# A change to a kernel

A Trainium2 kernel in Tile. Each change is traced through the code before it is run; then its result is given, and at the end why.

## The inputs

From the reference program:

~~~python
D_MODEL = 2048
BATCH = 1
SEQ = 256
DEPTH = 1
PLE_DIM = 256
N_HEADS = 16
HEAD_DIM = 128
D_ATTN = N_HEADS * HEAD_DIM
D_RNN = ((4 * D_MODEL // 3 + 255) // 256) * 256
N_RNN_BLOCKS = 16
RNN_BLOCK = D_RNN // N_RNN_BLOCKS
CONV_WIDTH = 4
LRU_C = 8.0
D_FF = ((8 * D_MODEL + 3 * 256 - 1) // (3 * 256)) * 256
Q_BLOCK = 128
EPS = 1e-6
IN_WIDTHS = (D_RNN, D_RNN, D_ATTN, D_ATTN, D_ATTN, D_MODEL, D_MODEL)
D_IN = sum(IN_WIDTHS)
IN_SPLIT_POINTS = tuple(int(v) for v in np.cumsum(IN_WIDTHS)[:-1])
DEPTH_2 = 2
D_MIX = D_MODEL
A_HEADS = 4
A_HEAD_DIM = 128
A_QK_HALF = A_HEAD_DIM // 2
D_A = A_HEADS * A_HEAD_DIM
B_HEADS = 8
B_HEAD_DIM = 128
D_B = B_HEADS * B_HEAD_DIM
DILATED_PATTERNS = ((128, 1), (512, 4), (2048, 16))
D_C = D_MIX - D_A - D_B
CONV_WIDTH_2 = 31
BLOCK = 128
N_BUCKETS = 32
MAX_DISTANCE = 2048
N_ATTN_HEADS = A_HEADS + B_HEADS
ALPHA = (2 * DEPTH_2) ** 0.25
BETA = (8 * DEPTH_2) ** -0.25
EPS_2 = 1e-5
D_IN_2 = sum(IN_SIZES)
def setup_inputs(seed=0):
    out = dict(first_inputs(seed))
    for name, value in second_inputs(seed + 1).items():
        if name != "x":
            out[name + "_2"] = value
    return out
def setup_inputs(seed=0):
    import zlib
    import numpy as np
    out = dict(_drawn_inputs(seed))
    spreads = {}
    factors = {'g_mix': 5.259,
     'b_rg_a': 8.0,
     'b_rg_x': 8.0,
     'q_gain': 8.0,
     'k_gain': 8.0,
     'g_ffn': 4.262,
     'g_ple': 27.907,
     'diff_lambda_2': 6.755,
     'diff_head_gain_2': 43.367,
     'conv_b_2': 8.0,
     'conv_ln_g_2': 41.856,
     'conv_ln_b_2': 38.124}
    for name, (base, spread) in spreads.items():
        noise = np.random.default_rng([zlib.crc32(name.encode()), seed]).standard_normal(out[name].shape)
        drawn = base * np.exp(spread * noise) if base else spread * noise
        out[name] = __import__('jax').numpy.asarray(drawn.astype(out[name].dtype))
    for name, factor in factors.items():
        out[name] = (out[name] * factor).astype(out[name].dtype)
    return out
~~~

## The kernel

This version passes the check below. Parts that the changes do not touch are left out, as marked.

~~~python
import math
from collections import deque
from contextlib import ExitStack, nullcontext
import numpy as np
import concourse.bass as bass
from concourse import mybir
from concourse._compat import with_exitstack
F32 = mybir.dt.float32
F32R = mybir.dt.float32r
AF = mybir.ActivationFunctionType
OP = mybir.AluOpType
AX = mybir.AxisListType
T = 256
D = 2048
KD = D // 128
D_RNN = 2816
KR = D_RNN // 128
RNN_BLOCK = 176
H1 = 16
D_FF = 5632
KF = D_FF // 128
EPS = 1e-6
EPS_2 = 1e-5
LRU_C = 8.0
DEPTH_2 = 2
A_H, B_H = 4, 8
TAPS = 31
ALPHA = (2 * DEPTH_2) ** 0.25
N_BUCKETS = 32
MAX_DISTANCE = 2048
NEG = -1e30
G = 8
LA = 3
WARM = 8
N_CHUNKS = 7852
NT = -(-N_CHUNKS // G)
COL_XR, COL_GR, COL_Q, COL_K, COL_V, COL_GA, COL_GB = 0, 22, 44, 60, 76, 92, 108
C2_AQ, C2_AK, C2_AV, C2_AG = 0, 4, 8, 12
C2_BQ, C2_BK, C2_BV, C2_BG = 16, 24, 32, 40
C2_CU, C2_CGLU, C2_CG = 48, 52, 56
VW = 512
VEC = {}
def _vec_layout():
    at = 0
    for name, n in (
        ("g_mix", KD), ("conv_w", 4 * KR), ("conv_b", KR), ("b_rg_a", KR), ("b_rg_x", KR),
        ("lru_lambda", KR), ("q_gain", 1), ("k_gain", 1), ("g_ffn", KD), ("g_ple", KD),
        ("head_gain0", 1), ("head_gain1", 1), ("dw0", 4 * TAPS), ("dw1", 4 * TAPS),
        ("cb0", 4), ("cb1", 4), ("clg0", 4), ("clg1", 4), ("clb0", 4), ("clb1", 4),
        ("ln0", 2 * KD), ("ln1", 2 * KD), ("lam0", 256), ("lam1", 256),
    ):
        VEC[name] = (at, n)
        at += n
    return at
NV = _vec_layout()
def rg_span(m):
    lo = (m * 128) // RNN_BLOCK * RNN_BLOCK
    hi = min(((m * 128 + 127) // RNN_BLOCK + 1) * RNN_BLOCK, D_RNN)
    return range(lo // 128, (hi - 1) // 128 + 1)
@with_exitstack
def hybrid_kernel(ctx, tc, wst, xin, pin, vec, cst, relb, onehot, out, order):
    nc = tc.nc
    V, S, PE = nc.vector, nc.scalar, nc.tensor
    fix = ctx.enter_context(tc.tile_pool(name="fix", bufs=1))
    pool = ctx.enter_context(tc.tile_pool(name="pool", bufs=1))
    wp = ctx.enter_context(tc.tile_pool(name="wp", bufs=1))
    ps = ctx.enter_context(tc.tile_pool(name="ps", bufs=1, space=bass.MemoryType.PSUM))
    dram = ctx.enter_context(tc.tile_pool(name="dram", bufs=1, space=bass.MemoryType.DRAM))
    ctx.enter_context(tc.manual_schedule(engines={mybir.EngineType.PE}))
    SETS = {AF.Ln: "natural_log_exp_and_others", AF.Exp: "natural_log_exp_and_others",
            AF.Sigmoid: "sigmoid_and_others", AF.Tanh: "sigmoid_and_others",
            AF.Silu: "silu_and_others", AF.Sqrt: "sqrt_and_others",
            AF.Gelu_apprx_tanh: "gelu_apprx_tanh_and_others"}
    epoch = {"set": None, "ins": []}
    after = mybir.DependencyInfo(mybir.DependencyClass.NoSync, mybir.DependencyReason.DATA)
    def act(o, i, func, **kw):
        if func not in SETS:
            return S.activation(o, i, func, **kw)
        if SETS[func] != epoch["set"]:
            p = S.preload_act_table_set(SETS[func]).ins
            for q in epoch["ins"]:
                tc.add_manual_dep(p, q.name, after, reason="table order")
            epoch["set"], epoch["ins"] = SETS[func], [p]
        r = S.activation(o, i, func, **kw)
        tc.add_manual_dep(r.ins, epoch["ins"][0].name, after, reason="table order")
        epoch["ins"].append(r.ins)
        return r
    uid = [0]
    def nm(s):
        uid[0] += 1
        return f"{s}_{uid[0]}"
    def ct(dt=F32, cols=256):
        return pool.tile([128, cols], dt, name=nm("c"), tag="c", bufs=95)
    def wt(cols=384):
        return pool.tile([128, cols], F32, name=nm("w"), tag="w", bufs=11)
    def st(cols=2):
        return pool.tile([128, cols], F32, name=nm("s"), tag="s", bufs=24)
    def pm(cols=256):
        return ps.tile([128, cols], F32, name=nm("pm"), tag="mm", bufs=4)
    def pa(cols=512):
        return ps.tile([128, cols], F32, name=nm("pa"), tag="at", bufs=2)
    def pst(cols=512):
        return ps.tile([128, cols], F32, name=nm("pst"), tag="st", bufs=2)
    x = fix.tile([128, KD, T], F32, name="x")
    sv = fix.tile([128, NV], F32, name="sv")
    cs = fix.tile([128, 640], F32, name="cs")
    gm = fix.tile([128, KD], F32, name="gm")
    nc.sync.dma_start(gm, vec[:, 0:KD])
    ident = cs[:, 0:128]
    negtri = cs[:, 128:256]
    maskneg = cs[:, 256:640]
    onesD = fix.tile([128, 128], F32, name="onesD")
    ones5 = fix.tile([128, 128], F32, name="ones5")
    ones1 = fix.tile([128, 128], F32, name="ones1")
    negones = fix.tile([128, 128], F32, name="negones")
    e6 = fix.tile([128, 1], F32, name="e6")
    e5 = fix.tile([128, 1], F32, name="e5")
    one = fix.tile([128, 1], F32, name="one")
    for t, val in ((onesD, 1.0 / D), (ones5, 1.0 / 512), (ones1, 1.0 / 128), (negones, -1.0),
                   (e6, EPS), (e5, EPS_2), (one, 1.0)):
        V.memset(t, val)
    eps_t = {EPS: e6, EPS_2: e5}
    def vcol(name, j=0):
        at, n = VEC[name]
        assert j < n
        return sv[:, at + j:at + j + 1]
    hi_t, lo_t = {}, {}
    state = {"prep": LA + 1}
    def prep(t):
        raw = wp.tile([128, G * 128], F32, name=nm("raw"), tag="raw", bufs=LA + 2)
        mid = G * 64 if t < 2 else 0
        if mid:
            nc.sync.dma_start(raw[:, :mid], wst[t, :, :mid])
            nc.sync.dma_start(x[:, 2 * t:2 * t + 2], xin[:, 2 * t:2 * t + 2])
        nc.sync.dma_start(raw[:, mid:], wst[t, :, mid:])
        if not mid and t < KD // 2:
            nc.sync.dma_start(x[:, 2 * t:2 * t + 2], xin[:, 2 * t:2 * t + 2])
        h = wp.tile([128, G * 128], F32R, name=nm("whi"), tag="whi", bufs=LA + 1)
        lo = wp.tile([128, G * 128], F32R, name=nm("wlo"), tag="wlo", bufs=LA + 1)
        n = 2 if t < 2 else 1
        for j in range(n):
            s = slice(j * G * 128 // n, (j + 1) * G * 128 // n)
            with tc.high_priority() if t >= KD // 2 else nullcontext():
                act(h[:, s], raw[:, s], AF.Copy)
                V.tensor_tensor(lo[:, s], raw[:, s], h[:, s].bitcast(F32), op=OP.subtract)
        hi_t[t], lo_t[t] = h, lo
    def wnext(key, kr, mc, n=1):
        i = len(order)
        t, c = divmod(i, G)
        assert c + n <= G
        while state["prep"] <= min(t + LA, NT - 1):
            prep(state["prep"])
            state["prep"] += 1
        for j in range(n):
            order.append((key, kr, mc + j))
        for old in [o for o in hi_t if o < t]:
            del hi_t[old], lo_t[old]
        s = slice(c * 128, (c + n) * 128)
        return hi_t[t][:, s], lo_t[t][:, s]
    def mm3(o, w, a, first, last):
        wh, wl = w
        ah, al = a
        PE.matmul(o, wh, ah, start=first, stop=False)
        PE.matmul(o, wh, al, start=False, stop=False)
        PE.matmul(o, wl, ah, start=False, stop=last)
    sides = deque()
    def nothing():
        pass
    def side(n=1):
        for _ in range(n):
            if sides:
                sides.popleft()()
    def flush():
        while sides:
            sides.popleft()()
    def proj(key, mc, ops, krs=None, cols=256, hooks={}, o=None):
        o = pm(cols) if o is None else o
        krs = list(krs if krs is not None else range(len(ops)))
        for j, (kr, a) in enumerate(zip(krs, ops)):
            if j in hooks:
                hooks[j]()
            mm3(o, wnext(key, kr, mc), a, j == 0, j == len(ops) - 1)
        return o
    def proj4(keys, ops, cols=256, hooks={}):
        os = [pm(cols) if j < 3 else pa(cols) for j in range(len(keys))]
        n = KD
        ws = [wnext(key, 0, mc) for key, mc in keys]
        for j in range(3):
            for o, w in zip(os, ws):
                PE.matmul(o, w[j // 2], ops[0][j % 2], start=j == 0, stop=False)
        for kr in range(1, n - 2):
            if kr in hooks:
                hooks[kr]()
            for o, (key, mc) in zip(os, keys):
                mm3(o, wnext(key, kr, mc), ops[kr], False, False)
        for o, (key, mc) in zip(os, keys):
            for kr in range(n - 2, n):
                mm3(o, wnext(key, kr, mc), ops[kr], False, kr == n - 1)
        return os
    def vproj(key, mc, ops, scale_cols, sides_between=True):
        os = [pm(512) for _ in range(2)]
        for kr, (ah, al) in enumerate(ops):
            wh, wl = wnext(key, kr, mc, 4)
            first, last = kr == 0, kr == len(ops) - 1
            for b, o in enumerate(os):
                tb = slice(b * 128, (b + 1) * 128)
                PE.matmul(o, ah[:, tb], wh, start=first, stop=False)
                PE.matmul(o, ah[:, tb], wl, start=False, stop=False)
                PE.matmul(o, al[:, tb], wh, start=False, stop=last)
            if sides_between and kr % 4 == 3:
                side()
        v = []
        for b, o in enumerate(os):
            row = []
            for j in range(2):
                t = ct()
                src = o[:, j * 256:(j + 1) * 256]
                if scale_cols is None:
                    act(t, src, AF.Copy)
                else:
                    act(t, src, AF.Copy, scale=scale_cols[:, b:b + 1])
                row += [t[:, 0:128], t[:, 128:256]]
            v.append(row)
        return v
    def split(src):
        h, lo = ct(F32R), ct(F32R)
        act(h, src, AF.Copy)
        V.tensor_tensor(lo, src, h.bitcast(F32), op=OP.subtract)
        return h, lo
    def split_g(src, gcol):
        h, lo = ct(F32R), ct(F32R)
        act(h, src, AF.Copy, scale=gcol)
        V.scalar_tensor_tensor(lo, src, gcol, h.bitcast(F32), op0=OP.mult, op1=OP.subtract)
        return h, lo
    def rsqrt(ms, eps, mk):
        y0, s = mk(), mk()
        act(y0, ms, AF.Ln, bias=eps_t[eps])
        act(y0, y0, AF.Exp, scale=-0.5)
        epoch["ins"].append(act(s, y0, AF.Square).ins)
        act(y0, y0, AF.Copy, scale=-0.5)
        V.scalar_tensor_tensor(s, ms, eps, s, op0=OP.add, op1=OP.mult)
        V.scalar_tensor_tensor(y0, s, -3.0, y0, op0=OP.add, op1=OP.mult)
        return y0
    def add_sq(acc, src, first, E=V):
        if first:
            return act(acc, src, AF.Square)
        t = ct()
        r = act(t, src, AF.Square)
        E.tensor_tensor(acc, acc, t, op=OP.add)
        return r
    def rms_scale(acc):
        p = pst()
        PE.matmul(p[:, :256], onesD, acc, start=True, stop=True)
        return rsqrt(p[:, :256], EPS, ct)
    warm = pa()
    for j in range(WARM):
        PE.matmul(warm[:, 0:128], ones5, onesD, start=True, stop=True)
    ops, acc, behind = [], ct(), []
    def first_ops(k):
        h, lo = ct(F32R), ct(F32R)
        if k % 2:
            V.tensor_scalar(h, x[:, k], gm[:, k:k + 1], None, op0=OP.mult)
        else:
            with tc.high_priority() if k == 0 else nullcontext():
                act(h, x[:, k], AF.Copy, scale=gm[:, k:k + 1])
        r = V.scalar_tensor_tensor(lo, x[:, k], gm[:, k:k + 1], h.bitcast(F32), op0=OP.mult, op1=OP.subtract)
        ops.append((h, lo))
        behind[:] = [r, add_sq(acc, x[:, k], k == 0, nc.gpsimd)]
    for t in range(LA + 1):
        prep(t)
        first_ops(2 * t)
        first_ops(2 * t + 1)
    rr = {}
    def late_loads():
        nc.sync.dma_start(sv, vec)
    def more_ops():
        k = len(ops)
        first_ops(k)
        first_ops(k + 1)
    def token_scale():
        with tc.high_priority():
            rr["R"] = rms_scale(acc)
        pc = pst()
        for b in range(2):
            PE.matmul(pc[:, 2 * b:2 * b + 2], acc[:, b * 128:(b + 1) * 128], onesD[:, 0:2], start=True, stop=True)
        rr["Rc"] = rsqrt(pc[:, 0:4:2], EPS, st)
    first4 = proj4([("w_in", COL_XR), ("w_in", COL_GR), ("w_in", COL_XR + 1), ("w_in", COL_GR + 1)], ops,
                   hooks={3: more_ops, 5: more_ops, 7: more_ops, 9: more_ops, 10: late_loads})
    for j, o in enumerate(first4):
        t = first4[j] = ct()
        with tc.high_priority():
            V.tensor_copy(t, o) if j % 2 else act(t, o, AF.Copy)
    sp = pool.tile([128, KR], F32, name="sp")
    cneg = pool.tile([128, KR], F32, name="cneg")
    cpos = pool.tile([128, KR], F32, name="cpos")
    a0 = VEC["lru_lambda"][0]
    lam = sv[:, a0:a0 + KR]
    stack = ExitStack()
    for r in behind:
        stack.enter_context(tc.issue_after(r.ins))
    qscale = pool.tile([128, 1], F32, name="qscale")
    V.tensor_scalar(qscale, vcol("q_gain"), 1.0 / math.sqrt(128.0), None, op0=OP.mult)
    act(sp, lam, AF.Abs)
    act(sp, sp, AF.Exp, scale=-1.0)
    act(sp, sp, AF.Ln, bias=one)
    V.tensor_scalar(cpos, lam, -1.0, 0.0, op0=OP.mult, op1=OP.max)
    V.tensor_tensor(sp, sp, cpos, op=OP.add)
    V.tensor_scalar(cneg, sp, -LRU_C, None, op0=OP.mult)
    V.tensor_scalar(cpos, sp, LRU_C, None, op0=OP.mult)
    nlams, gcols = [], []
    for layer in range(DEPTH_2):
        lam_init = 0.8 - 0.6 * math.exp(-0.3 * layer)
        nlam, gcol = fix.tile([128, 1], F32, name=f"nlam{layer}"), fix.tile([128, 1], F32, name=f"gcol{layer}")
# ... lines 314 to 318 left out
        act(ls, ls, AF.Exp)
        V.tensor_tensor(nlam, ls[:, 1:2], ls[:, 0:1], op=OP.subtract)
        V.tensor_scalar(nlam, nlam, -lam_init, None, op0=OP.add)
        V.tensor_scalar(gcol, vcol(f"head_gain{layer}"), 1.0 - lam_init, None, op0=OP.mult)
        nlams.append(nlam)
        gcols.append(gcol)
    stack.close()
    xc, xcs, gr, rt, it, yr = {}, {}, {}, {}, {}, {}
    def xr_job(m):
        o = first4[2 * m] if m < 2 else first5 if m == 2 else proj("w_in", COL_XR + m, ops)
        R = rr["R"]
        pad = wt(259)
        V.memset(pad[:, 0:3], 0.0)
        with tc.high_priority():
            V.tensor_tensor(pad[:, 3:259], o, R, op=OP.mult)
        c = ct()
        V.tensor_scalar(c, pad[:, 0:256], vcol("conv_w", m), vcol("conv_b", m), op0=OP.mult, op1=OP.add)
        for k in range(1, 4):
            V.scalar_tensor_tensor(c, pad[:, k:k + 256], vcol("conv_w", k * KR + m), c, op0=OP.mult, op1=OP.add)
        xc[m], xcs[m] = c, split(c)
    def gr_job(m):
        o = first4[2 * m + 1] if m < 2 else proj("w_in", COL_GR + m, ops)
        R = rr["R"]
        gr[m] = ct()
        with tc.high_priority():
            V.tensor_tensor(gr[m], o, R, op=OP.mult)
    def rg_job(m):
        span = rg_span(m)
        both = pm(512)
        for j, (key, d) in enumerate((("rg_a", rt), ("rg_x", it))):
            proj(key, m, [xcs[k] for k in span], span, o=both[:, j * 256:(j + 1) * 256])
            d[m] = ct()
        with tc.high_priority():
            for j, d in enumerate((rt, it)):
                act(d[m], both[:, j * 256:(j + 1) * 256], AF.Copy)
        for k in [k for k in xcs if all(k not in rg_span(mm) for mm in range(m + 1, KR))]:
            del xcs[k]
    at = {}
    def lru(ms):
        tt = {}
        def sig(ms):
            for m in ms:
                act(rt[m], rt[m], AF.Sigmoid, bias=vcol("b_rg_a", m))
                act(it[m], it[m], AF.Sigmoid, bias=vcol("b_rg_x", m))
        def tanh():
            for m in ms:
                tt[m] = ct()
                act(tt[m], rt[m], AF.Tanh, scale=cpos[:, m:m + 1])
                nc.gpsimd.tensor_tensor(it[m], it[m], xc.pop(m), op=OP.mult)
        def decay():
            for m in ms:
                act(rt[m], rt[m], AF.Exp, scale=cneg[:, m:m + 1])
                s = ct()
                act(s, rt[m], AF.Square)
                V.scalar_tensor_tensor(tt[m], s, 1.0, tt[m], op0=OP.add, op1=OP.mult)
        def gelu():
            for m in ms:
                act(gr[m], gr[m], AF.Gelu_apprx_tanh)
        def root():
            for m in ms:
                act(tt[m], tt[m], AF.Sqrt)
                nc.gpsimd.tensor_tensor(it[m], it[m], tt[m], op=OP.mult)
        def scan(ms):
            for m in ms:
                V.tensor_tensor_scan(tt[m], rt[m], it[m], initial=0.0, op0=OP.mult, op1=OP.add)
                V.tensor_tensor(gr[m], gr[m], tt[m], op=OP.mult)
                yr[m] = split(gr[m])
                del gr[m], rt[m], it[m], tt[m]
        h = (len(ms) + 1) // 2
        sides.extend([lambda: sig(ms[:h]), lambda: sig(ms[h:]), tanh, decay, gelu, root,
                      lambda: scan(ms[:h]), lambda: scan(ms[h:])])
    ready, batch = 0, []
    first5 = proj("w_in", COL_XR + 2, ops, hooks={8: token_scale})
    for m in range(KR):
        xr_job(m)
        side()
        gr_job(m)
        side()
        while ready < KR and rg_span(ready)[-1] <= m - min(2 if m < 4 else 1, KR - 1 - m):
            rg_job(ready)
            side()
            batch.append(ready)
            ready += 1
            if len(batch) == 4 or ready == KR:
                lru(tuple(batch))
                batch = []
    assert ready == KR
    R, Rc = rr["R"], rr["Rc"]
    nc.sync.dma_start(cs, cst[:, :640])
    gates = {}
    def gate_job(m, col):
        o = proj("w_in", col + m, ops)
        t = ct()
        with tc.high_priority():
            V.tensor_tensor(t, o, R, op=OP.mult)
        gates[m] = t
    for m in range(KD):
        gate_job(m, COL_GA)
        side()
    flush()
    for m in range(KD):
        act(gates[m], gates[m], AF.Sigmoid)
    yrl = [yr.pop(m) for m in range(KR)]
    for m in range(KD):
        o = proj("w_rnn_out", m, yrl)
        V.tensor_tensor(gates[m], o, gates[m], op=OP.mult)
    mixr = dict(gates)
    gates.clear()
    del yrl
    def head_norm(src, gcol):
        s = ct()
        act(s, src, AF.Square)
        p = pst()
        PE.matmul(p[:, :256], ones1, s, start=True, stop=True)
        return p
    def head_job(col, gcol):
        o = proj("w_in", col, ops)
        q = ct()
        with tc.high_priority():
            V.tensor_tensor(q, o, R, op=OP.mult)
        s = ct()
        act(s, q, AF.Square)
        def fin():
            p = pst()
            PE.matmul(p[:, :256], ones1, s, start=True, stop=True)
            r = rsqrt(p[:, :256], EPS, ct)
            V.scalar_tensor_tensor(q, q, gcol, r, op0=OP.mult, op1=OP.mult)
        return q, fin
    yo = {}
    def stick_stages(h, q, k, v0, v1):
        d = {}
        def s1():
            p = pa()
            PE.matmul(p[:, 0:256], k[:, 0:128], q, start=True, stop=True)
            PE.matmul(p[:, 256:384], k[:, 128:256], q[:, 128:256], start=True, stop=True)
            z, t = wt(), wt()
            V.tensor_tensor(z, p[:, :384], maskneg, op=OP.add)
            act(t, z, AF.Abs)
            act(t, t, AF.Exp, scale=-1.0)
            act(t, t, AF.Ln, bias=one)
            V.scalar_tensor_tensor(t, z, 0.0, t, op0=OP.max, op1=OP.add)
            d["z"], d["t"] = z, t
        def s2():
            p = pa()
            t, z = d["t"], d["z"]
            PE.matmul(p[:, 0:256], negtri, t[:, 0:256], start=True, stop=False)
            PE.matmul(p[:, 128:256], negones, t[:, 256:384], start=False, stop=True)
            PE.matmul(p[:, 256:384], negtri, t[:, 256:384], start=True, stop=True)
            V.tensor_tensor(z, p[:, :384], z, op=OP.add)
            act(z, z, AF.Exp)
        def s3():
            p = pa()
            w = d["z"]
            PE.matmul(p[:, 0:256], v0, w[:, 0:256], start=True, stop=False)
            PE.matmul(p[:, 128:256], v1, w[:, 256:384], start=False, stop=True)
            yo[h] = split(p[:, 0:256])
            d.clear()
        return s1, s2, s3
    def interleave(stages, urgent=False):
        n = len(stages)
        k = len(stages[0])
        def step(i):
            for j in range(k - 1, -1, -1):
                if 0 <= i - 2 * j < n:
                    with tc.high_priority() if urgent else nullcontext():
                        stages[i - 2 * j][j]()
        return [lambda i=i: step(i) for i in range(n + 2 * (k - 1))]
    for g in range(4):
        qs, ks = [], []
        late = []
        for lst, col, gc in ((qs, COL_Q, qscale), (ks, COL_K, vcol("k_gain"))):
            for j in range(4):
                q, fin = head_job(col + 4 * g + j, gc)
                lst.append(q)
                side()
                late.append(fin)
                if len(late) > 1:
                    late.pop(0)()
        v = vproj("w_in", COL_V + 4 * g, ops, Rc)
        late.pop(0)()
        flush()
        sides.extend(interleave([stick_stages(4 * g + j, qs[j], ks[j], v[0][j], v[1][j]) for j in range(4)]))
    del qs, ks, v, q, fin
    for m in range(KD):
        gate_job(m, COL_GB)
        side()
    flush()
    for m in range(KD):
        act(gates[m], gates[m], AF.Sigmoid)
    del ops
    yol = [yo.pop(h) for h in range(H1)]
    mix = []
    for m in range(KD):
        o = proj("w_attn_out", m, yol)
        V.tensor_tensor(gates[m], o, gates[m], op=OP.mult)
        V.tensor_tensor(gates[m], gates[m], mixr[m], op=OP.add)
        mix.append(split(gates[m]))
    gates.clear()
    mixr.clear()
    del yol
    ops = []
    acc = ct()
    for m in range(KD):
        o = proj("w_o", m, mix)
        V.tensor_tensor(x[:, m], o, x[:, m], op=OP.add)
        ops.append(split_g(x[:, m], vcol("g_ffn", m)))
        add_sq(acc, x[:, m], m == 0)
    del mix
    R = None
    bias = pool.tile([128, A_H + B_H, 256], F32, name="bias")
    rows = dram.tile([A_H + B_H, 384], F32, name="rows")
    scratch = dram.tile([A_H + B_H, 128, 384], F32, name="scratch")
    rel_sb = pool.tile([N_BUCKETS, A_H + B_H], F32, name="rel_sb")
    oh = pool.tile([N_BUCKETS, 384], F32, name="oh", tag="w", bufs=11)
    nc.gpsimd.dma_start(rel_sb, relb)
    nc.gpsimd.dma_start(oh, onehot)
    lc = wt()
    nc.gpsimd.dma_start(lc[:A_H + B_H], cst[:A_H + B_H, 640:1024])
    def bias_build():
        p = pa()
        PE.matmul(p[:A_H + B_H, :384], rel_sb, oh, start=True, stop=True)
        V.tensor_tensor(lc[:A_H + B_H], p[:A_H + B_H, :384], lc[:A_H + B_H], op=OP.add)
        nc.gpsimd.dma_start(rows, lc[:A_H + B_H])
        nc.gpsimd.dma_start(scratch, bass.AP(tensor=rows.tensor, offset=rows.offset,
                                             ap=[[384, A_H + B_H], [0, 128], [1, 384]]))
        nc.gpsimd.dma_start(bias, bass.AP(tensor=scratch.tensor, offset=scratch.offset + 127,
                                          ap=[[383, 128], [128 * 384, A_H + B_H], [1, 256]]))
    sides.append(bias_build)
    half = KF // 2
    for hf in range(2):
        hid = []
        for f in range(half):
            m = hf * half + f
            og = proj("w_ffn_gu", m, ops)
            ou = proj("w_ffn_gu", KF + m, ops) if R is None else None
            R = R if ou is None else rms_scale(acc)
            s = ct()
            V.tensor_tensor(s, og, R, op=OP.mult)
            act(s, s, AF.Silu)
            side()
            ou = ou or proj("w_ffn_gu", KF + m, ops)
            V.tensor_tensor(s, ou, s, op=OP.mult)
            hid.append(split(s))
        if hf:
            ops2, acc = [], ct()
            del ops
            psplit = []
            for k in range(2):
                t = ct()
                nc.gpsimd.dma_start(t, pin[:, k])
                psplit.append(split(t))
        for m in range(KD):
            o = proj("w_ffn_down", m, hid, range(hf * half, (hf + 1) * half))
# ... lines 572 to 574 left out
            if hf:
                ops2.append(split_g(x[:, m], vcol("g_ple", m)))
                add_sq(acc, x[:, m], m == 0)
        del hid
    flush()
# ... lines 580 to 582 left out
    for m in range(KD):
# ... lines 584 to 586 left out
        if m % 2:
            for j in range(2):
                pp.append(ct())
                with tc.high_priority():
                    if m % 4 == 1:
                        V.tensor_copy(pp[-1], both[:, j * 256:(j + 1) * 256])
                    else:
                        act(pp[-1], both[:, j * 256:(j + 1) * 256], AF.Copy)
    R = rms_scale(acc)
    nops = []
    for m in range(KD):
        o = proj("w_ple_gate", m, ops)
        t = ct()
        V.tensor_tensor(t, o, R, op=OP.mult)
        act(t, t, AF.Sigmoid)
        V.tensor_tensor(t, t, pp[m], op=OP.mult)
        V.tensor_tensor(x[:, m], x[:, m], t, op=OP.add)
        nops.append(split(x[:, m]))
    ops = nops
    del nops, pp, psplit
    def softmax(p, h, scale):
        s = wt()
        b = bias[:, h]
        V.scalar_tensor_tensor(s[:, 0:256], p[:, 0:256], scale, b, op0=OP.mult, op1=OP.add)
        V.scalar_tensor_tensor(s[:, 256:384], p[:, 256:384], scale, b[:, 128:256], op0=OP.mult, op1=OP.add)
        mx, l = st(), st()
        V.reduce_max(mx[:, 0:1], s[:, 0:256], axis=AX.X)
        V.reduce_max(mx[:, 1:2], s[:, 256:384], axis=AX.X)
        V.tensor_scalar(mx, mx, -1.0, None, op0=OP.mult)
        act(s[:, 0:256], s[:, 0:256], AF.Exp, bias=mx[:, 0:1], accum_out=l[:, 0:1])
        act(s[:, 256:384], s[:, 256:384], AF.Exp, bias=mx[:, 1:2], accum_out=l[:, 1:2])
        V.reciprocal(l, l)
        return s, l
    def scale_rows(s, l):
        V.tensor_scalar(s[:, 0:256], s[:, 0:256], l[:, 0:1], None, op0=OP.mult)
        V.tensor_scalar(s[:, 256:384], s[:, 256:384], l[:, 1:2], None, op0=OP.mult)
    def scores(q, k, lo, hi):
        p = pa()
        PE.matmul(p[:, 0:256], q[lo:hi, 128:256], k[lo:hi, :], start=True, stop=True)
        PE.matmul(p[:, 256:384], q[lo:hi, 0:128], k[lo:hi, 0:128], start=True, stop=True)
        return p
    def transposed(s):
        p = pa()
        PE.transpose(p[:, 0:128], s[:, 256:384], ident)
        PE.transpose(p[:, 128:256], s[:, 0:128], ident)
        PE.transpose(p[:, 256:384], s[:, 128:256], ident)
        w = wt()
        act(w, p[:, :384], AF.Copy)
        return w
    def weighted(w, v0, v1):
        p = pa()
        PE.matmul(p[:, 0:256], v0, w[:, 0:256], start=True, stop=False)
        PE.matmul(p[:, 128:256], v1, w[:, 256:384], start=False, stop=True)
        return p[:, 0:256]
    def dil_stages(h, q, k, v0, v1, res):
        d = {}
        def s1():
            d["s"], l = softmax(scores(q, k, 0, 128), A_H + h, 128.0 ** -0.5)
            scale_rows(d["s"], l)
        def s2():
            d["w"] = transposed(d.pop("s"))
        def s3():
            o = weighted(d.pop("w"), v0, v1)
            t = ct()
            V.tensor_copy(t, o)
            res[h] = t
        return s1, s2, s3
    def diff_stages(h, q, k, v0, v1, nlam, gcol, res):
        d = {}
        def s1():
            d["a"], l = softmax(scores(q, k, 0, 64), h, 64.0 ** -0.5)
            scale_rows(d["a"], l)
        def s1b():
            s, l = softmax(scores(q, k, 64, 128), h, 64.0 ** -0.5)
            a = d["a"]
            V.tensor_tensor(l, l, nlam.to_broadcast([128, 2]), op=OP.mult)
            V.scalar_tensor_tensor(a[:, 0:256], s[:, 0:256], l[:, 0:1], a[:, 0:256], op0=OP.mult, op1=OP.add)
            V.scalar_tensor_tensor(a[:, 256:384], s[:, 256:384], l[:, 1:2], a[:, 256:384], op0=OP.mult, op1=OP.add)
        def s2():
            d["w"] = transposed(d.pop("a"))
        def s3():
            o = weighted(d.pop("w"), v0, v1)
            t, s = ct(), ct()
            act(t, o, AF.Copy)
            act(s, o, AF.Square)
            d["t"], d["s"] = t, s
        def s4():
            t = d.pop("t")
            p = pst()
            PE.matmul(p[:, :256], ones1, d.pop("s"), start=True, stop=True)
            r = rsqrt(p[:, :256], EPS_2, ct)
            V.scalar_tensor_tensor(t, t, gcol, r, op0=OP.mult, op1=OP.mult)
            res[h] = t
        return s1, s1b, s2, s3, s4
    for layer in range(DEPTH_2):
        W = f"w_in_2_{layer}"
        lam_init = 0.8 - 0.6 * math.exp(-0.3 * layer)
        nlam, gcol = nlams[layer], gcols[layer]
        hp, cacc = [], []
        dq = deque()
        def folded(o):
            wgb = st()
            t = ct()
            with tc.high_priority():
                V.tensor_copy(wgb, o[:, 256:258])
                V.tensor_scalar(wgb[:, 0:1], wgb[:, 0:1], -1.0, None, op0=OP.mult)
                V.scalar_tensor_tensor(t, ln["mean"], wgb[:, 0:1], o[:, 0:256], op0=OP.mult, op1=OP.add)
            V.tensor_tensor(t, t, ln["r"], op=OP.mult)
            return t, wgb[:, 1:2]
        def glu(c, u, g):
            s = ct()
            act(s, g[0], AF.Sigmoid, **({} if g[1] is None else {"bias": g[1]}))
            pad = wt(286)
            V.memset(pad[:, 0:30], 0.0)
            if u[1] is None:
                V.tensor_tensor(pad[:, 30:286], u[0], s, op=OP.mult)
            else:
                V.scalar_tensor_tensor(pad[:, 30:286], u[0], u[1], s, op0=OP.add, op1=OP.mult)
            hp.append(pad)
            a = ct()
            cacc.append(a)
            def tap(k):
                wcol = vcol(f"dw{layer}", 4 * k + c)
                if k == 0:
                    V.tensor_scalar(a, pad[:, 0:256], wcol, vcol(f"cb{layer}", c), op0=OP.mult, op1=OP.add)
                else:
                    V.scalar_tensor_tensor(a, pad[:, k:k + 256], wcol, a, op0=OP.mult, op1=OP.add)
            for k in range(TAPS):
                dq.append(lambda k=k: tap(k))
        def bg(n):
            for _ in range(n):
                if dq:
                    dq.popleft()()
        if layer:
# ... lines 721 to 723 left out
            for c in range(4):
                if c > 1:
                    o4 += [folded(proj(W, col + c, dgs, cols=258)) for col in (C2_CU, C2_CGLU)]
                glu(c, o4[2 * c], o4[2 * c + 1])
                for m in range(4 * c, 4 * c + 4):
# ... lines 729 to 734 left out
        def plain(col):
            o = proj(W, col, ops)
            t = ct()
            with tc.high_priority():
                act(t, o, AF.Copy)
            return t
# ... lines 741 to 758 left out
        def conv_sum():
            s = ct()
            V.tensor_tensor(s, cacc[0], cacc[1], op=OP.add)
            V.tensor_tensor(s, s, cacc[2], op=OP.add)
            V.tensor_tensor(s, s, cacc[3], op=OP.add)
            cn["s"] = s
        def conv_center():
            p = pst()
            PE.matmul(p[:, :256], ones5, cn.pop("s"), start=True, stop=True)
            for c in range(4):
                V.tensor_tensor(cacc[c], cacc[c], p[:, :256], op=OP.subtract)
            q = ct()
            for c in range(4):
                add_sq(q, cacc[c], c == 0)
            cn["q"] = q
        def conv_norm():
            p = pst()
            PE.matmul(p[:, :256], ones5, cn.pop("q"), start=True, stop=True)
            r = rsqrt(p[:, :256], EPS_2, ct)
            for c in range(4):
                V.tensor_tensor(cacc[c], cacc[c], r, op=OP.mult)
# ... lines 780 to 806 left out
        def gated(key, kr, value):
            t = pre.pop(key)
            act(t, t, AF.Silu)
            V.tensor_tensor(t, value, t, op=OP.mult)
            yops.append((kr, split(t)))
# ... lines 812 to 830 left out
        last = layer == DEPTH_2 - 1
# ... lines 832 to 853 left out
        for m in range(KD):
# ... lines 855 to 858 left out
            if m == 1:
                p = pst()
                PE.matmul(p[:, :256], ones1, x[:, 0], start=True, stop=True)
                act(shift, p[:, :256], AF.Copy)
                V.tensor_tensor(x[:, 0], x[:, 0], shift, op=OP.subtract)
                centred(0)
                for j in range(1, KD):
                    V.scalar_tensor_tensor(x[:, j], x[:, j], ALPHA, shift, op0=OP.mult, op1=OP.subtract)
            V.tensor_tensor(x[:, m], x[:, m], o, op=OP.add)
            centred(m)
        sq = ct()
        act(sq, x[:, KD - 1], AF.Square)
        del yops, yo2
        ln = {}
        def stats():
            pd, pq = pst(), pst()
            PE.matmul(pd[:, 0:256], onesD, accd, start=True, stop=False)
            PE.matmul(pq[:, 0:256], onesD, accq, start=True, stop=False)
            PE.matmul(pd[:, 0:256], onesD, x[:, KD - 1], start=False, stop=True)
            PE.matmul(pq[:, 0:256], onesD, sq, start=False, stop=True)
            var, mean = ct(), ct()
            act(var, pd[:, 0:256], AF.Square)
            act(mean, pd[:, 0:256], AF.Copy)
            V.tensor_tensor(var, pq[:, 0:256], var, op=OP.subtract)
            ln["mean"], ln["r"] = mean, rsqrt(var, EPS_2, ct)
        def affine(m, E=S):
            g, b = (sv[:, lnat + 2 * m + j:lnat + 2 * m + j + 1] for j in range(2))
            if E is S:
                act(x[:, m], x[:, m], AF.Identity, bias=b, scale=g)
            else:
                E.tensor_scalar(x[:, m], x[:, m], g, b, op0=OP.mult, op1=OP.add)
        def normed(m):
            E = nc.gpsimd if m % 2 else V
            E.tensor_tensor(x[:, m], x[:, m], ln["mean"], op=OP.subtract)
            V.tensor_tensor(x[:, m], x[:, m], ln["r"], op=OP.mult)
            affine(m)
        if last:
            stats()
            P = nc.gpsimd
            def shift_by(E, lo, hi):
                E.tensor_tensor(x[:, lo:hi], x[:, lo:hi], ln["mean"].unsqueeze(1).to_broadcast([128, hi - lo, T]),
                                op=OP.subtract)
            def scale_by(E, lo, hi):
                E.tensor_tensor(x[:, lo:hi], x[:, lo:hi], ln["r"].unsqueeze(1).to_broadcast([128, hi - lo, T]), op=OP.mult)
            def store(lo, hi):
                nc.sync.dma_start(out[:, lo:hi], x[:, lo:hi])
            for lo in range(0, 12, 2):
                shift_by(V, lo, lo + 2)
            shift_by(P, 12, 14)
            shift_by(P, 14, 16)
            for m in (12, 13, 14, 15, 6, 7):
                scale_by(P, m, m + 1)
            for m in (0, 2, 4, 8, 10):
                scale_by(V, m, m + 2)
            for m in (0, 1, 12, 2, 3, 13, 4, 5, 14, 15):
                affine(m)
            for m in (8, 9, 10, 11, 6, 7):
                affine(m, V)
            store(0, 4)
            store(8, 12)
            store(12, 14)
            store(4, 6)
            store(6, 8)
            store(14, 16)
def _bucket(d):
    d = np.maximum(d, 0)
    exact = N_BUCKETS // 2
    df = np.maximum(d, 1).astype(np.float64)
    large = exact + (np.log(df / exact) / math.log(MAX_DISTANCE / exact) * (N_BUCKETS - exact)).astype(np.int64)
    return np.where(d < exact, d, np.minimum(large, N_BUCKETS - 1))
def _constants():
    c = np.zeros((128, 1024), np.float32)
    i = np.arange(128)
    c[:, 0:128] = np.eye(128)
    c[:, 128:256] = -(i[:, None] >= i[None, :]).astype(np.float32)
    m = np.where(i[:, None] < i[None, :], 0.0, NEG)
    c[:, 256:384] = m
    c[:, 512:640] = m
    t = 255 - np.arange(384)
    c[:A_H, 640:1024] = np.where(t >= 0, 0.0, NEG)
    n = (t <= 128).astype(int) + (t % 4 == 0) + (t % 16 == 0)
    c[A_H:A_H + B_H, 640:1024] = np.where((t >= 0) & (n > 0), np.log(np.maximum(n, 1)), NEG)
    oh = ((_bucket(t)[None, :] == np.arange(N_BUCKETS)[:, None]) & (t >= 0)[None, :]).astype(np.float32)
    return c, oh
def _pack_vectors(a):
    v = np.zeros((128, NV), np.float32)
    def put(name, z):
        at, n = VEC[name]
        v[:, at:at + n] = np.asarray(z).reshape(n, 128).T
# ... lines 948 to 956 left out
        at, n = VEC[f"lam{i}"]
# ... lines 958 to 976 left out
def kernel(**inputs):
# ... lines 978 to 982 left out
    def ein(name, shape):
        return nc.dram_tensor(name, shape, F32, kind="ExternalInput").ap()
# ... lines 985 to 987 left out
    out = nc.dram_tensor("out_dram", (128, KD, T), F32, kind="ExternalOutput").ap()
# ... lines 989 to 992 left out
    cst, onehot = _constants()
# ... lines 994 to 1006 left out
~~~

## The check

Each version is built for the chip and then run in the instruction-level simulator with its race detector on. The run must end, and the outputs must be finite and agree with the reference within bounds. A version can fail by a data race, a semaphore race, a deadlock, NaN or inf, wrong values, a read of memory that it has not written, or a refusal by the build. The simulator fills memory that was never written with NaN and refuses most reads of bytes that still belong to an earlier tile. Tile gives a tile its slot at its first write; tiles of one tag take their slots in the order in which the code first writes them, while other ready work may be reordered; a deadlock over slots is found when the kernel is built.

## Change 1, to the kernel above

~~~diff
--- before.py
+++ after.py
@@ -31,7 +31,8 @@
 NEG = -1e30
 G = 8
 LA = 3
-WARM = 8
+WARM = 9
+NW = 14
 N_CHUNKS = 7852
 NT = -(-N_CHUNKS // G)
 COL_XR, COL_GR, COL_Q, COL_K, COL_V, COL_GA, COL_GB = 0, 22, 44, 60, 76, 92, 108
@@ -90,9 +91,9 @@
         uid[0] += 1
         return f"{s}_{uid[0]}"
     def ct(dt=F32, cols=256):
-        return pool.tile([128, cols], dt, name=nm("c"), tag="c", bufs=95)
-    def wt(cols=384):
-        return pool.tile([128, cols], F32, name=nm("w"), tag="w", bufs=11)
+        return pool.tile([128, cols], dt, name=nm("c"), tag="c", bufs=101)
+    def wt(cols=384, dt=F32):
+        return pool.tile([128, cols], dt, name=nm("w"), tag="w", bufs=NW)
     def st(cols=2):
         return pool.tile([128, cols], F32, name=nm("s"), tag="s", bufs=24)
     def pm(cols=256):
@@ -126,12 +127,13 @@
         return sv[:, at + j:at + j + 1]
     hi_t, lo_t = {}, {}
     state = {"prep": LA + 1}
-    def prep(t):
+    def prep(t, between=lambda: None):
         raw = wp.tile([128, G * 128], F32, name=nm("raw"), tag="raw", bufs=LA + 2)
         mid = G * 64 if t < 2 else 0
         if mid:
             nc.sync.dma_start(raw[:, :mid], wst[t, :, :mid])
-            nc.sync.dma_start(x[:, 2 * t:2 * t + 2], xin[:, 2 * t:2 * t + 2])
+            for k in range(2 * t, 2 * t + 2):
+                nc.sync.dma_start(x[:, k], xin[:, k])
         nc.sync.dma_start(raw[:, mid:], wst[t, :, mid:])
         if not mid and t < KD // 2:
             nc.sync.dma_start(x[:, 2 * t:2 * t + 2], xin[:, 2 * t:2 * t + 2])
@@ -139,6 +141,8 @@
         lo = wp.tile([128, G * 128], F32R, name=nm("wlo"), tag="wlo", bufs=LA + 1)
         n = 2 if t < 2 else 1
         for j in range(n):
+            if j:
+                between()
             s = slice(j * G * 128 // n, (j + 1) * G * 128 // n)
             with tc.high_priority() if t >= KD // 2 else nullcontext():
                 act(h[:, s], raw[:, s], AF.Copy)
@@ -265,18 +269,27 @@
                 act(h, x[:, k], AF.Copy, scale=gm[:, k:k + 1])
         r = V.scalar_tensor_tensor(lo, x[:, k], gm[:, k:k + 1], h.bitcast(F32), op0=OP.mult, op1=OP.subtract)
         ops.append((h, lo))
-        behind[:] = [r, add_sq(acc, x[:, k], k == 0, nc.gpsimd)]
+        behind[:] = [r]
+    def squares(k):
+        for j in (k, k + 1):
+            behind.append(add_sq(acc, x[:, j], j == 0, nc.gpsimd))
+    def first_two(k):
+        first_ops(k)
+        first_ops(k + 1)
     for t in range(LA + 1):
-        prep(t)
-        first_ops(2 * t)
-        first_ops(2 * t + 1)
+        prep(t, lambda: first_two(2 * t))
+        if t > 1:
+            first_two(2 * t)
+        if t:
+            squares(2 * t - 2)
+    squares(2 * LA)
     rr = {}
     def late_loads():
         nc.sync.dma_start(sv, vec)
     def more_ops():
         k = len(ops)
-        first_ops(k)
-        first_ops(k + 1)
+        first_two(k)
+        squares(k)
     def token_scale():
         with tc.high_priority():
             rr["R"] = rms_scale(acc)
@@ -404,7 +417,6 @@
                 batch = []
     assert ready == KR
     R, Rc = rr["R"], rr["Rc"]
-    nc.sync.dma_start(cs, cst[:, :640])
     gates = {}
     def gate_job(m, col):
         o = proj("w_in", col + m, ops)
@@ -425,22 +437,32 @@
     mixr = dict(gates)
     gates.clear()
     del yrl
-    def head_norm(src, gcol):
-        s = ct()
-        act(s, src, AF.Square)
-        p = pst()
-        PE.matmul(p[:, :256], ones1, s, start=True, stop=True)
-        return p
+    nc.sync.dma_start(cs, cst[:, :640])
+    ones1r = fix.tile([128, 128], F32R, name="ones1r")
+    negonesr = fix.tile([128, 128], F32R, name="negonesr")
+    negtrir = fix.tile([128, 128], F32R, name="negtrir")
+    for r, f in ((ones1r, ones1), (negonesr, negones), (negtrir, negtri)):
+        act(r, f, AF.Copy)
+    def pool_split(s, mk):
+        h, lo = mk(), mk()
+        act(h, s, AF.Copy)
+        nc.gpsimd.tensor_tensor(lo, s, h.bitcast(F32), op=OP.subtract)
+        return h, lo
+    def sum2(o, w, a, first=True, last=True):
+        PE.matmul(o, w, a[0], start=first, stop=False)
+        PE.matmul(o, w, a[1], start=False, stop=last)
     def head_job(col, gcol):
         o = proj("w_in", col, ops)
         q = ct()
         with tc.high_priority():
             V.tensor_tensor(q, o, R, op=OP.mult)
         s = ct()
-        act(s, q, AF.Square)
+        with tc.high_priority():
+            act(s, q, AF.Square)
+            s = pool_split(s, lambda: ct(F32R))
         def fin():
             p = pst()
-            PE.matmul(p[:, :256], ones1, s, start=True, stop=True)
+            sum2(p[:, :256], ones1r, s)
             r = rsqrt(p[:, :256], EPS, ct)
             V.scalar_tensor_tensor(q, q, gcol, r, op0=OP.mult, op1=OP.mult)
         return q, fin
@@ -457,13 +479,12 @@
             act(t, t, AF.Exp, scale=-1.0)
             act(t, t, AF.Ln, bias=one)
             V.scalar_tensor_tensor(t, z, 0.0, t, op0=OP.max, op1=OP.add)
-            d["z"], d["t"] = z, t
+            d["z"], d["t"] = z, pool_split(t, lambda: wt(384, F32R))
         def s2():
             p = pa()
             t, z = d["t"], d["z"]
-            PE.matmul(p[:, 0:256], negtri, t[:, 0:256], start=True, stop=False)
-            PE.matmul(p[:, 128:256], negones, t[:, 256:384], start=False, stop=True)
-            PE.matmul(p[:, 256:384], negtri, t[:, 256:384], start=True, stop=True)
+            sum2(p[:, 0:384], negtrir, t, last=False)
+            sum2(p[:, 128:256], negonesr, [a[:, 256:384] for a in t], first=False)
             V.tensor_tensor(z, p[:, :384], z, op=OP.add)
             act(z, z, AF.Exp)
         def s3():
@@ -492,10 +513,11 @@
                 lst.append(q)
                 side()
                 late.append(fin)
-                if len(late) > 1:
+                if len(late) > 2:
                     late.pop(0)()
         v = vproj("w_in", COL_V + 4 * g, ops, Rc)
-        late.pop(0)()
+        for fin in late:
+            fin()
         flush()
         sides.extend(interleave([stick_stages(4 * g + j, qs[j], ks[j], v[0][j], v[1][j]) for j in range(4)]))
     del qs, ks, v, q, fin
@@ -525,11 +547,11 @@
         add_sq(acc, x[:, m], m == 0)
     del mix
     R = None
-    bias = pool.tile([128, A_H + B_H, 256], F32, name="bias")
+    bias = []
     rows = dram.tile([A_H + B_H, 384], F32, name="rows")
     scratch = dram.tile([A_H + B_H, 128, 384], F32, name="scratch")
     rel_sb = pool.tile([N_BUCKETS, A_H + B_H], F32, name="rel_sb")
-    oh = pool.tile([N_BUCKETS, 384], F32, name="oh", tag="w", bufs=11)
+    oh = pool.tile([N_BUCKETS, 384], F32, name="oh", tag="w", bufs=NW)
     nc.gpsimd.dma_start(rel_sb, relb)
     nc.gpsimd.dma_start(oh, onehot)
     lc = wt()
@@ -541,8 +563,10 @@
         nc.gpsimd.dma_start(rows, lc[:A_H + B_H])
         nc.gpsimd.dma_start(scratch, bass.AP(tensor=rows.tensor, offset=rows.offset,
                                              ap=[[384, A_H + B_H], [0, 128], [1, 384]]))
-        nc.gpsimd.dma_start(bias, bass.AP(tensor=scratch.tensor, offset=scratch.offset + 127,
-                                          ap=[[383, 128], [128 * 384, A_H + B_H], [1, 256]]))
+    def bias_load(h):
+        bias.append(ct())
+        nc.gpsimd.dma_start(bias[h], bass.AP(tensor=scratch.tensor, offset=scratch.offset + h * 128 * 384 + 127,
+                                             ap=[[383, 128], [1, 256]]))
     sides.append(bias_build)
     half = KF // 2
     for hf in range(2):
@@ -602,11 +626,13 @@
         V.tensor_tensor(t, t, pp[m], op=OP.mult)
         V.tensor_tensor(x[:, m], x[:, m], t, op=OP.add)
         nops.append(split(x[:, m]))
+        if m < A_H + B_H:
+            bias_load(m)
     ops = nops
     del nops, pp, psplit
     def softmax(p, h, scale):
         s = wt()
-        b = bias[:, h]
+        b = bias[h]
         V.scalar_tensor_tensor(s[:, 0:256], p[:, 0:256], scale, b, op0=OP.mult, op1=OP.add)
         V.scalar_tensor_tensor(s[:, 256:384], p[:, 256:384], scale, b[:, 128:256], op0=OP.mult, op1=OP.add)
         mx, l = st(), st()
@@ -669,11 +695,11 @@
             t, s = ct(), ct()
             act(t, o, AF.Copy)
             act(s, o, AF.Square)
-            d["t"], d["s"] = t, s
+            d["t"], d["s"] = t, pool_split(s, lambda: ct(F32R))
         def s4():
             t = d.pop("t")
             p = pst()
-            PE.matmul(p[:, :256], ones1, d.pop("s"), start=True, stop=True)
+            sum2(p[:, :256], ones1r, d.pop("s"))
             r = rsqrt(p[:, :256], EPS_2, ct)
             V.scalar_tensor_tensor(t, t, gcol, r, op0=OP.mult, op1=OP.mult)
             res[h] = t
@@ -908,18 +934,17 @@
             shift_by(P, 14, 16)
             for m in (12, 13, 14, 15, 6, 7):
                 scale_by(P, m, m + 1)
-            for m in (0, 2, 4, 8, 10):
+            for m in (0, 2, 4, 8):
                 scale_by(V, m, m + 2)
-            for m in (0, 1, 12, 2, 3, 13, 4, 5, 14, 15):
+            affine(8, V)
+            affine(9, V)
+            scale_by(V, 10, 12)
+            for m in (10, 11, 6, 7):
+                affine(m, V)
+            for m in (12, 13, 0, 1, 14, 15, 2, 3, 4, 5):
                 affine(m)
-            for m in (8, 9, 10, 11, 6, 7):
-                affine(m, V)
-            store(0, 4)
-            store(8, 12)
-            store(12, 14)
-            store(4, 6)
-            store(6, 8)
-            store(14, 16)
+            for lo in (12, 0, 14, 8, 2, 10, 4, 6):
+                store(lo, lo + 2)
 def _bucket(d):
     d = np.maximum(d, 0)
     exact = N_BUCKETS // 2
~~~

### Trace

1. The diff in order.
- `WARM` 8→9; `NW = 14`; `ct` 95→101 slots; `wt` 11→14 slots with a dtype.
- `prep` takes `between`, and for t<2 loads `x` one column block at a time. `first_two` and `squares` are separated, and `behind` is filled differently.
- The `cs` load moves after `w_rnn_out`. `head_norm` goes. `ones1r`, `negonesr`, `negtrir`, `pool_split` and `sum2` are new.
- `head_job`, stick `s1`/`s2` and diff `s3`/`s4` use split F32R operands. The `late` queue deepens by one.
- `bias` becomes twelve `ct` tiles loaded by `bias_load`.
- The final layer's scale, affine and store order changes.

2. Space per partition. A `ct` slot is that of its widest tile, 258×4 = 1032 B, padded to 1056, so six more add 6336. A `w` slot is 1536 B, so three more add 4608. Three fix tiles of 512 B add 1536. Sum: +12480. The removed bias tile was 12×256×4 = 12288. The net is 192 bytes more, and PSUM tags are untouched. `oh` carries the same `bufs=NW` as `wt`, so the tag agrees with itself.

3. Startup. t=0: `prep` has n=2, so at j=1 `between()` runs `first_two(0)`; both `x` DMAs and the first half of raw are already issued. t=1: `first_two(2)`, then `squares(0)`. t=2: n=1, no callback, `if t > 1` runs `first_two(4)`, then `squares(2)`. t=3: `first_two(6)`, `squares(4)`. Then `squares(6)`. `ops` holds 8 pairs in order 0..7. The lambda reads `t` at once, so no late binding. Is `acc` written before it is added to? `squares(0)` has j==0, which writes `acc` by Square, and j=1 is the first GpSimd add. Hooks at kr=3,5,7,9 bring `ops` to 10,12,14,16, ahead of their use.

4. `behind` ends as `[r, sq14, sq15]`: `first_ops` resets it to `[r]` and `squares` appends the ACT instructions. `issue_after` is entered three times, with two on ScalarE. All three are earlier than what follows, so the edges make no cycle. The first `rms_scale(acc)` sits in `token_scale`, hook 8 of `first5`, after all sixteen squares.

5. `cs` moves. Who reads `negtri`, `maskneg` or `ident` earlier? The printed RNN and gate code does not. The first read is now `act(r, f, AF.Copy)` for `negtrir`, right after the DMA in code; the tracked RAW orders it. `head_norm` has no printed caller; hidden lines cannot be checked.

6. Operand legality of the new split. `act(h, s, AF.Copy)` writes F32R, then `nc.gpsimd.tensor_tensor(lo, s, h.bitcast(F32))` has SBUF operands only: `s` is a `ct` or the softplus `wt`, never PSUM. The Trainium skill's PSUM page bars GpSimd from PSUM, and no operand here is there. Both matmul operands are F32R, as in `mm3`. Weights 1/128, -1 and 0 round exactly, and hi+lo keeps nearly all of the fp32 mantissa, so values hold. Masked z is -1e30: Abs, Exp(-1e30)=0, Ln(1)=0, and max(z,0)+0=0, so no infinity enters the split.

7. Stick `s2` in one bank. `sum2(p[:, 0:384], negtrir, t, last=False)`: hi with start clears the bank bits and writes 384 columns (1536 B of 2048), lo adds. Then `negonesr` on columns 256:384 of hi and lo adds into 128:256 with start=False, where bits are set. The PSUM page says a matmul without the first flag adds where the bit is set, so the block sum equals the former three matmuls. Columns 0:128 and 256:384 never get stop; the last flag has no observable effect on hardware by the same page, and 0:128 had none before. No second start clears a group, which is simpler than before.

8. `w` slots. Head i does s1 at step i, s2 at i+2, s3 at i+4, later stages first. At step 3: z0..z3 = 4, hi/lo of heads 2 and 3 = 4, t3 = 1, total 9 of 14. Could order block it? h3 needs only a free slot, and s3(0) on PE depends on z0 and v, not on h3. In layers the demand is that of before against three more slots.

9. `ct` slots in the first block. Gate A end: ops 32 + yr 44 + gates 16 + R 1 = 93. Head jobs, g=3, last job: ops 32 + mixr 16 + R 1 + yo 16 + new q/k 8 + group-2 yo 8 at most, 81; add v 4 and temporaries: three pending pairs 6, a square 1, rsqrt 2. That gives 94. Gate B at m=14: 32+16+1+32+15 = 96. All are under 101; the deeper `late` fits. `late` itself: pops from the third entry on run six fins, then `for fin in late` runs the last two before `stick_stages` use q and k.

10. PLE phase. Start: ops 32 + pp 16 + psplit 4 (dying) + R 1 = 53. Middle, m=7: nops 16, bias 8, pp 8, ops 32, R 1 = 65. End: nops 32 + bias 12 + ops 32 + R 1 = 77. Room remains.

11. Layer phase. Bias now holds 12 of 101, so 89 serve the rest against 95. Is that enough? Estimate: ops 32, cacc 4, and pre/res/yops which trade one-for-one up to about 28, in-flight q, k, v of perhaps 20, diff temporaries now two larger. That is in the high eighties at the pessimistic end, though inputs die as PE advances. Lines 741-758 and 780-853 are left out, so the sum cannot be formed; the known near-limit of 95 came from steps like gate B, not necessarily from here. This stays open as a possible slot deadlock.

12. Bias addressing. `offset + h*128*384 + 127`, ap `[[383,128],[1,256]]`: top index in a head is 127+127·383+255 = 49023 < 49152. h=0 and h=11 match the old middle stride. `bias_build` runs through `side()` in the FFN, before m=0 of PLE. `bias_load(m)` appends in index order, and `softmax` reads `bias[h]` up to 11. `scratch` is still a tracked tile.

13. Diff `s3` splits the square, `s4` does `sum2` with `ones1r` into `pst`. `t` is untouched. The values match.

14. Final order. Scales: V 0-5, 8-11; P 12-15, 6, 7. Affine: V 8,9,10,11,6,7; ScalarE 12,13,0,1,14,15,2,3,4,5; each once, after its scale. Stores at lo 12,0,14,8,2,10,4,6 cover 16 blocks once, after their affine.

15. Weighing. No certain fault was met. The riskiest new accesses are the twelve long-lived `ct` bias tiles; their bytes are closed by the line `bias.append(ct())` followed by the DMA, and only the hidden layer lines leave slot pressure unsettled. A deadlock is the chief alternative, and the forecast is a pass.

Verdict before the run: it passes the check (chance of passing: 82 in 100).

### Result

The version passed the check.

## Why change 1 passed

A near version deadlocked:

~~~text
DeadlockException: Deadlock detected!
Tile c_695_4388 (needed by I-4389, InstActivation from kernel.py::79) is waiting for a slot of tag 'c' of pool 'pool' (bufs=91); all of that tag's slots are held by c_100_561, c_13_126, c_14_127, c_15_130, c_16_131, c_21_147, c_22_148, c_23_151, c_24_152, c_277_1694, c_278_1695, c_279_1700, c_280_1701, c_289_1769, c_290_1770, c_291_1775, c_292_1776, c_30_168, c_31_169, c_32_172, c_33_173, c_385_2386, c_386_2387, c_387_2392, c_388_2393, c_400_2471, c_401_2472, c_402_2477, c_403_2478, c_45_235, c_46_236, c_47_239, c_48_240, c_504_3184, c_505_3188, c_506_3189, c_507_3194, c_508_3195, c_515_3235,  [cut]
[cut]
~~~

From that version to this one (the hunks that bear on the fault; 7 others are left out):

~~~diff
--- before.py
+++ after.py
@@ -92,7 +92,7 @@
         return f"{s}_{uid[0]}"
     def ct(dt=F32, cols=256):
-        return pool.tile([128, cols], dt, name=nm("c"), tag="c", bufs=91)
-    def wt(cols=384):
-        return pool.tile([128, cols], F32, name=nm("w"), tag="w", bufs=NW)
+        return pool.tile([128, cols], dt, name=nm("c"), tag="c", bufs=101)
+    def wt(cols=384, dt=F32):
+        return pool.tile([128, cols], dt, name=nm("w"), tag="w", bufs=NW)
     def st(cols=2):
         return pool.tile([128, cols], F32, name=nm("s"), tag="s", bufs=24)
@@ -545,5 +548,5 @@
     del mix
     R = None
-    bias = pool.tile([128, A_H + B_H, 256], F32, name="bias")
+    bias = []
     rows = dram.tile([A_H + B_H, 384], F32, name="rows")
     scratch = dram.tile([A_H + B_H, 128, 384], F32, name="scratch")
@@ -561,6 +564,8 @@
         nc.gpsimd.dma_start(scratch, bass.AP(tensor=rows.tensor, offset=rows.offset,
                                              ap=[[384, A_H + B_H], [0, 128], [1, 384]]))
-        nc.gpsimd.dma_start(bias, bass.AP(tensor=scratch.tensor, offset=scratch.offset + 127,
-                                          ap=[[383, 128], [128 * 384, A_H + B_H], [1, 256]]))
+    def bias_load(h):
+        bias.append(ct())
+        nc.gpsimd.dma_start(bias[h], bass.AP(tensor=scratch.tensor, offset=scratch.offset + h * 128 * 384 + 127,
+                                             ap=[[383, 128], [1, 256]]))
     sides.append(bias_build)
     half = KF // 2
@@ -622,9 +627,11 @@
         V.tensor_tensor(x[:, m], x[:, m], t, op=OP.add)
         nops.append(split(x[:, m]))
+        if m < A_H + B_H:
+            bias_load(m)
     ops = nops
     del nops, pp, psplit
     def softmax(p, h, scale):
         s = wt()
-        b = bias[:, h]
+        b = bias[h]
         V.scalar_tensor_tensor(s[:, 0:256], p[:, 0:256], scale, b, op0=OP.mult, op1=OP.add)
         V.scalar_tensor_tensor(s[:, 256:384], p[:, 256:384], scale, b[:, 128:256], op0=OP.mult, op1=OP.add)
~~~

One place where the count is high is the end of gate A, before `w_rnn_out`. Every `ct` tile there has a reader still to come: `ops` 16 pairs = 32, for the head jobs; `yr` 22 pairs = 44; `gates` 16; `R` 1. That is 93. No `yr` pair is free until the last `w_rnn_out` job. The line `tag="c", bufs=101` leaves eight slots; the kernel before the change had 95.

The near version had `bufs=91`, and 93 tiles do not fit in it at once. Its message names tag `c` with 91 slots. Holders such as `c_13_126`, `c_14_127` are likely first-layer `ops`, and pairs such as `c_277_1694`, `c_278_1695` likely `yr` splits. The waiting activation goes through `act`, and its tile number directly precedes it, as with `s = ct()` and `act(s, rt[m], AF.Square)` in `decay`. That call also fits the count. `decay` of the fifth `lru` batch runs in the `side()` after the second gate job of gate A. At that point `ops` hold 32, the `yr` of four batches 32, `R` 1, `gr`, `rt` and `it` of m 16 to 21 hold 18, `tt` 4, `xc` of m 20 and 21 hold 2, and `gates` 2. That is 91, and the new `s` would be the 92nd. The place is inferred, since the message is cut.

The room comes from `bias = []` with `bias.append(ct())`. The fixed bias tile of 12288 bytes existed for the whole kernel; its space now serves the shared tag and is claimed only from the PLE gate loop on. The deciding rule, that a tile needs a free slot at its first write, is in the stated check and the message. Twelve slots then stay with bias, and the build found no deadlock in the layers. Tile found the near deadlock while building, so nothing reached a chip.

The trace in hindsight. The forecast was right. Step 9 holds the useful count: its gate A sum, "ops 32 + yr 44 + gates 16 + R 1 = 93", is one that 91 slots cannot hold and 101 can. It does not count the earlier point in the gate A loop where `lru` still runs and 92 tiles are needed. 77 in step 10 and 49023 in step 12 recount correctly. Step 11 rested on left-out lines and an estimate in "the high eighties"; the pass settles that the layers fit beside twelve bias tiles, and so closes the slot deadlock held open there and in step 15. The trace ranked that unseen place above gate A, in whose loop the near version most likely stopped, early and with `lru` work still pending.

To carry over. When a change resizes a shared tile tag or moves a fixed tile into it, add up the tiles that still have a later reader at each phase boundary, and where deferred work of one phase overlaps the next, and compare the sum with `bufs`; here 93 fits 101 and 95 but not 91.
